# A change to a kernel

A Trainium2 kernel in Tile for eight cores. Each change is traced through the code before it is run; then its result is given, and at the end why.

## The inputs

From the reference program:

~~~python
D_MODEL = 1024
BATCH = 1
SEQ = 2048
DEPTH = 1
CHUNK = 64
SB_BLOCK = 128
PLE_DIM = 256
MIX_WIDTH = D_MODEL
SB_WIDTH = MIX_WIDTH // 2
ML_WIDTH = MIX_WIDTH - SB_WIDTH
SB_HEADS = 8
SB_HEAD_DIM = SB_WIDTH // SB_HEADS
ML_HEADS = 4
ML_HEAD_DIM = ML_WIDTH // ML_HEADS
CONV_K = 4
EPS = 1e-6
SPLIT_SIZES = (SB_WIDTH, SB_WIDTH, SB_WIDTH, SB_WIDTH, ML_WIDTH, ML_WIDTH, ML_WIDTH, ML_WIDTH, ML_WIDTH, ML_HEADS, ML_HEADS)
N_IN = 4 * SB_WIDTH + 5 * ML_WIDTH + 2 * ML_HEADS
kernel_name = 'hybrid_stickbreaking_mlstm_block'
_drawn_inputs = setup_float32
def setup_float32(seed: int = 0) -> dict:
    key = jax.random.key(0)
    ks = jax.random.split(key, 15)
    nrm = jax.random.normal
    f32 = jnp.float32
    return {
        'x': nrm(ks[0], (BATCH, SEQ, D_MODEL), f32),
        'p': nrm(ks[1], (DEPTH, BATCH, SEQ, PLE_DIM), f32),
        'pre_norm_w': 1.0 + 0.05 * nrm(ks[2], (DEPTH, D_MODEL), f32),
        'w_in': nrm(ks[3], (DEPTH, D_MODEL, N_IN), f32) * D_MODEL ** -0.5,
        'ml_conv_w': nrm(ks[4], (DEPTH, CONV_K, 2 * ML_WIDTH), f32) * CONV_K ** -0.5,
        'ml_conv_b': 0.02 * nrm(ks[5], (DEPTH, 2 * ML_WIDTH), f32),
        'ml_i_bias': 0.1 * nrm(ks[6], (DEPTH, ML_HEADS), f32),
        'ml_f_bias': jnp.linspace(3.0, 6.0, ML_HEADS, dtype=f32)[None, :] + 0.01 * nrm(ks[7], (DEPTH, ML_HEADS), f32),
        'sb_norm_w': 1.0 + 0.05 * nrm(ks[8], (DEPTH, SB_WIDTH), f32),
        'ml_norm_w': 1.0 + 0.05 * nrm(ks[9], (DEPTH, ML_WIDTH), f32),
        'w_out': nrm(ks[10], (DEPTH, MIX_WIDTH, D_MODEL), f32) * MIX_WIDTH ** -0.5,
        'post_norm_w': 1.0 + 0.05 * nrm(ks[11], (DEPTH, D_MODEL), f32),
        'ple_w_up': nrm(ks[12], (DEPTH, PLE_DIM, D_MODEL), f32) * PLE_DIM ** -0.5,
        'ple_w_gate': nrm(ks[13], (DEPTH, D_MODEL, D_MODEL), f32) * D_MODEL ** -0.5,
        'ple_b_gate': 0.02 * nrm(ks[14], (DEPTH, D_MODEL), f32),
    }
def setup_float32(seed=0):
    import zlib
    import numpy as np
    out = dict(_drawn_inputs(seed))
    spreads = {}
    factors = {'ml_conv_b': 5.754, 'ml_i_bias': 64.0, 'ple_b_gate': 22.889}
    for name, (base, spread) in spreads.items():
        noise = np.random.default_rng([zlib.crc32(name.encode()), seed]).standard_normal(out[name].shape)
        drawn = base * np.exp(spread * noise) if base else spread * noise
        out[name] = __import__('jax').numpy.asarray(drawn.astype(out[name].dtype))
    for name, factor in factors.items():
        out[name] = (out[name] * factor).astype(out[name].dtype)
    return out
def setup_inputs():
    return {k: jnp.asarray(v).astype(jnp.bfloat16) for k, v in setup_float32(0).items()}
~~~

## The kernel

This version passes the check below. Parts that the changes do not touch are left out, as marked.

~~~python
import math
from contextlib import ExitStack
import concourse.bass as bass
from concourse import mybir
from concourse.libnrt import PhysicalAddress, get_dma_mask_from_physical, logical_to_physical_core_id
AF = mybir.ActivationFunctionType
ALU = mybir.AluOpType
AX = mybir.AxisListType
F32 = mybir.dt.float32
BF = mybir.dt.bfloat16
FH = mybir.dt.float16
EPS = 1e-6
GROUPS = [list(range(8))]
NOSYNC = mybir.DependencyInfo(mybir.DependencyClass.NoSync, mybir.DependencyReason.DATA)
def input_shard_spec():
    return {}
class ActOrder:
    SETS = {AF.Tanh: 0, AF.Exp: 0, AF.Softplus: 1}
    def __init__(self, tc):
        self.tc, self.nc = tc, tc.nc
        self.prev, self.cur, self.which = [], [], None
    def __call__(self, out, in_, func, **kw):
        inst = self.nc.scalar.activation(out, in_, func, **kw)
        s = self.SETS.get(func)
        if s is None:
            return inst
        if s != self.which:
            self.prev, self.cur, self.which = self.cur, [], s
        for p in self.prev:
            self.tc.add_manual_dep(inst.ins, p.ins.name, NOSYNC, reason="act table order")
        self.cur.append(inst)
        return inst
def kernel(tc, ins, outs):
# ... lines 34 to 37 left out
    with ExitStack() as st:
        con = st.enter_context(tc.sbuf_pool(name="con", bufs=1))
        big = st.enter_context(tc.sbuf_pool(name="big", bufs=2))
        sb = st.enter_context(tc.sbuf_pool(name="sb", bufs=2))
        pj = st.enter_context(tc.psum_pool(name="pj", bufs=2))
        pz = st.enter_context(tc.psum_pool(name="pz", bufs=3))
        po_ = st.enter_context(tc.psum_pool(name="po", bufs=1))
        pm = st.enter_context(tc.psum_pool(name="pm", bufs=2))
        def bank(name):
            return pm.tile([128, 512], F32, tag="pm", name=name)
        def tbank(name):
            return pm.tile([128, 8, 128], BF, tag="pm", name=name)
        ENG = mybir.EngineType
        sched = tc.manual_schedule(engines={ENG.SP, ENG.Activation, ENG.DVE, ENG.Pool, ENG.PE})
        sched.__enter__()
        xt = {}
        fin = [con.tile([128, 1024], BF, name=f"fin{c}") for c in range(2)]
        def load_x(key, row):
            t = sb.tile([128, 1024], BF, tag="xt", bufs=4, name="xt")
            d = nc.sync.dma_start(out=t[:], in_=x[row, :])
            xt[key] = t
            return d
# ... lines 60 to 66 left out
        prew = con.tile([128, 8], BF, name="prew")
        with nc.allow_non_contiguous_dma(reason="small per-channel vector"):
            nc.scalar.dma_start(out=prew[:], in_=ins["pre_norm_w"][0].rearrange("(k p) -> p k", p=128))
        wqk = con.tile([128, 8, 128], BF, name="wqk")
        wml = con.tile([128, 8, 128], BF, name="wml")
        wt = con.tile([128, 8, 322], BF, name="wt")
        wif = con.tile([128, 8, 5], BF, name="wif")
        def wsl(dst, off, n):
            nc.sync.dma_start(out=dst, in_=w_in[:, bass.ds(off, n)].rearrange("(k p) c -> p k c", p=128))
# ... lines 76 to 85 left out
        convw = con.tile([128, 4], BF, name="convw")
        convb = con.tile([128, 1], BF, name="convb")
        ifb = con.tile([128, 2], BF, name="ifb")
# ... lines 89 to 95 left out
        warm = con.tile([128, 1], F32, name="warm")
        nc.vector.memset(warm[:], 0.0)
        act(warm[:], warm[:], AF.Tanh)
        mhalf = con.tile([128, 4], F32, name="mhalf")
        nc.vector.memset(mhalf[:], -0.5)
        idb = con.tile([128, 128], BF, name="idb")
        idf = con.tile([128, 128], F32, name="idf")
# ... lines 103 to 105 left out
        def rsqrt(ssq, n, w, tag="", bufs=2):
            p = ssq.shape[0]
            ms = sb.tile([p, w], F32, tag=f"ms{w}{tag}", name="ms", bufs=bufs)
            nc.vector.tensor_scalar(ms[:], ssq, 1.0 / n, EPS, op0=ALU.mult, op1=ALU.add)
            r = sb.tile([p, w], F32, tag=f"rs{w}{tag}", name="rs", bufs=bufs)
            nc.gpsimd.tensor_tensor(r[:], ms[:], mhalf[0:p, 0:w], ALU.pow)
            return r
        xL = [big.tile([128, 8, 512], BF, tag="xl", bufs=2, name=f"xL{e}") for e in range(2)]
        xG = big.tile([128, 8, 8, 128], BF, tag="xg", bufs=1, name="xG")
        def norm_a(t):
            junk = sb.tile([128, 1024], BF, tag="junk", bufs=1, name="junk")
            ssq = sb.tile([128, 1], F32, tag="ssq", bufs=3, name="ssq")
            act(junk[:], t[:], AF.Square, accum_out=ssq[:])
            return t, rsqrt(ssq[:], 1024, 1, "x", 3)
        def norm_b(tr):
            t, r = tr
            u = sb.tile([128, 1024], BF, tag="r1k", bufs=2, name="u")
            nc.vector.tensor_scalar(u[:], t[:], r[:], None, op0=ALU.mult)
            tp = tbank("tp")
            for k in range(8):
                nc.tensor.transpose(tp[:, k, :], u[:, 128 * k : 128 * k + 128], idb[:])
            return tp
        def warm_pe(n):
            for _ in range(n):
                w = pz.tile([128, 512], F32, tag="z", name="w")
                nc.tensor.matmul(w[:], fin[1][:, 0:128], fin[1][:, 0:512], start=True, stop=True)
        def norm_c(tp, dst):
            nc.vector.tensor_copy(dst, tp[:])
        def fold(w, n):
            for k in range(8):
                nc.vector.tensor_scalar(w[:, k, 0:n], w[:, k, 0:n], prewf[:, k : k + 1], None, op0=ALU.mult)
        qk = con.tile([128, 2048], BF, name="qk")
        dup = con.tile([128, 2048], BF, name="dup")
        mlT = con.tile([128, 2, 2048], BF, name="mlT")
        tok = con.tile([128, 16, 322], BF, name="tok")
        gif = con.tile([128, 2, 16], F32, name="gif")
        gz = con.tile([128, 16, 128], BF, name="gz")
        go = con.tile([128, 16, 64], BF, name="go")
        cT = con.tile([128, 16], F32, name="cT")
        eg = con.tile([128, 4, 16], F32, name="eg")
        DT = con.tile([128, 16, 128], BF, name="DT")
        msgS = [con.tile([128, 8, 64], BF, name=f"msgS{c}") for c in range(2)]
        rcvS = [con.tile([128, 8, 64], BF, name=f"rcvS{c}") for c in range(2)]
        msgM = [con.tile([128, 8, 33], F32, name=f"msgM{c}") for c in range(2)]
        rcvM = [con.tile([128, 8, 33], F32, name=f"rcvM{c}") for c in range(2)]
        def bf_view(m):
            return m[:].rearrange("p r f -> p (r f)").bitcast(BF).rearrange("p (r f) -> p r f", r=8)
        C32 = con.tile([128, 65], F32, name="C32")
        m0 = con.tile([1, 1], F32, name="m0")
        evac = {}
        def x_rhs(p, k):
            return xL[p // 3][:, k, :] if p in (0, 3) else xG[:, 4 * (p - 1) : 4 * p, k, :]
        def x_lhs(p, q, k):
            return xL[p // 3][:, k, 128 * q : 128 * q + 128] if p in (0, 3) else xG[:, 4 * (p - 1) + q, k, :]
        def tokens(p):
            for q in range(4):
                i = 4 * p + q
                ps = pj.tile([128, 512], F32, tag="pj", name="ps")
                for k in range(8):
                    nc.tensor.matmul(ps[:, 0:322], x_lhs(p, q, k), wt[:, k, :], start=(k == 0), stop=(k == 7))
                    if k == 3:
                        yield
                evac["t", i] = nc.vector.tensor_copy(tok[:, i, 0:320], ps[:, 0:320])
                nc.vector.tensor_tensor(gif[:, :, i], ps[:, 320:322], ifb[:], ALU.add)
                yield
        mine = sb.tile([128, 8, 128], BF, tag="t8", bufs=2, name="mine")
        aa, bb_ = {}, {}
        prewf = con.tile([128, 8], F32, name="prewf")
        tiles = [(xt[t], xL[0][:, :, 128 * t : 128 * t + 128]) for t in range(4)] + [(xt["own"], mine[:])]
        warm_pe(11)
        for step in range(7):
# ... lines 177 to 185 left out
        warm_pe(2)
        nc.vector.tensor_tensor(wt[:, :, 320:322], wif[:, :, 0:5:4], prewf[:].unsqueeze(2).to_broadcast([128, 8, 2]), ALU.mult)
        fold(wt, 320)
        tk0 = tokens(0)
        for _ in range(4):
            next(tk0)
        fold(wqk, 128)
        sched.__exit__(None, None, None)
        fold(wml, 128)
        with tc.collective(replica_groups=GROUPS, shared_outs=[xG[:]], sems=1) as cc:
            inc = cc.remote_dma_broadcast_einops(
                xG[:].rearrange("p r k t -> p r (k t)"), mine[:].rearrange("p k t -> p (k t)"),
                remote_sem=cc.sems[0], repeat="R p f -> S p R f")
            cc.wait_inc(cc.sems[0], inc, acquire=[xG[:]])
        def norm_T(t, dst):
            norm_c(norm_b(norm_a(t)), dst)
        mneg4 = con.tile([128, 4, 128], BF, name="mneg4")
        nc.gpsimd.memset(mneg4[:], 0.0)
        nc.gpsimd.affine_select(out=mneg4[:], in_=mneg4[:], pattern=[[0, 4], [1, 128]], compare_op=ALU.is_ge, fill=-30000.0, base=0, channel_multiplier=-1)
        mstr = con.tile([128, 128], BF, name="mstr")
        nc.gpsimd.memset(mstr[:], 0.0)
        nc.gpsimd.affine_select(out=mstr[:], in_=mstr[:], pattern=[[1, 128]], compare_op=ALU.is_gt, fill=-1e9, base=0, channel_multiplier=-1)
        all8 = con.tile([128, 128], FH, name="all8")
        nc.gpsimd.memset(all8[:], -8.0)
        tri8 = con.tile([128, 128], FH, name="tri8")
        nc.gpsimd.affine_select(out=tri8[:], in_=all8[:], pattern=[[-1, 128]], compare_op=ALU.is_ge, fill=0.0, base=0, channel_multiplier=1)
        sel = con.tile([96, 8], BF, name="sel")
        nc.gpsimd.memset(sel[:], 0.0)
        for g in range(3):
            nc.gpsimd.affine_select(out=sel[:], in_=sel[:], pattern=[[-1, 8]], compare_op=ALU.not_equal, fill=1.0, base=-32 * g, channel_multiplier=1)
        ones8 = con.tile([8, 128], F32, name="ones8")
        nc.vector.memset(ones8[:], 1.0)
        ones1b = con.tile([1, 128], BF, name="ones1b")
        nc.vector.memset(ones1b[:], 1.0)
        LNS = math.log(128 ** -0.5 / 4.0)
        xres = [con.tile([128, 1024], BF, name=f"xres{c}") for c in range(2)]
        ptok = [con.tile([128, 256], BF, name=f"ptok{c}") for c in range(2)]
        nwb = con.tile([128, 1024], BF, name="nwb")
        postw = con.tile([128, 1024], BF, name="postw")
        bg = con.tile([1, 1024], BF, name="bg")
        wu = con.tile([128, 2, 1024], BF, name="wu")
        SYNC = mybir.DependencyInfo(mybir.DependencyClass.Sync, mybir.DependencyReason.DATA)
        def late_loads():
            ds = []
            for c in range(2):
                ds.append(nc.sync.dma_start(out=xres[c][:], in_=x[bass.ds(c * 1024 + pid * 128, 128), :]))
                ds.append(nc.sync.dma_start(out=ptok[c][:], in_=ins["p"][0, 0][bass.ds(c * 1024 + pid * 128, 128), :]))
            ds.append(nc.sync.dma_start(out=wu[:], in_=ins["ple_w_up"][0].rearrange("(k p) c -> p k c", p=128)))
            for e, nm in enumerate(("sb_norm_w", "ml_norm_w")):
                ds.append(nc.sync.dma_start(out=nwb[:, 512 * e : 512 * e + 512], in_=ins[nm][0:1, :].to_broadcast([128, 512])))
            ds.append(nc.sync.dma_start(out=postw[:], in_=ins["post_norm_w"][0:1, :].to_broadcast([128, 1024])))
            ds.append(nc.sync.dma_start(out=bg[:], in_=ins["ple_b_gate"][0:1, :]))
        nc.gpsimd.memset(tok[:, :, 320:321], 1.0)
        nc.gpsimd.memset(C32[:], 0.0)
        nc.gpsimd.memset(m0[:], 0.0)
        rawprev = [None]
        copies = []
        def behind_copies(d):
            for c in copies:
                tc.add_manual_dep(d.ins, c.ins.name, NOSYNC, reason="queue order")
        def sb_features(p):
            ts_ = slice(512 * p, 512 * p + 512)
            ps = pj.tile([128, 512], F32, tag="pj", name="ps")
            for k in range(8):
                nc.tensor.matmul(ps[:], wqk[:, k, :], x_rhs(p, k), start=(k == 0), stop=(k == 7))
                if k == 3:
                    yield
            evac[p] = nc.scalar.copy(qk[:, ts_], ps[:])
            nc.sync.dma_start(out=dup[0:64, ts_], in_=qk[64:128, ts_])
            nc.sync.dma_start(out=dup[64:128, ts_], in_=qk[0:64, ts_])
            yield
        def ml_features(p):
            ts_ = slice(512 * p, 512 * p + 512)
            ps = pj.tile([128, 512], F32, tag="pj", name="ps")
            for k in range(8):
                nc.tensor.matmul(ps[:], wml[:, k, :], x_rhs(p, k), start=(k == 0), stop=(k == 7))
                if k == 3:
                    yield
            raw = sb.tile([128, 515], BF, tag="raw", name="raw")
            if p == 0:
                nc.gpsimd.memset(raw[:, 0:3], 0.0)
            else:
                nc.vector.tensor_copy(raw[:, 0:3], rawprev[0][:, 512:515])
            rawprev[0] = raw
            nc.scalar.copy(raw[:, 3:515], ps[:])
            acc = sb.tile([128, 512], F32, tag="acc", name="acc")
            nc.vector.tensor_scalar(acc[:], raw[:, 0:512], convw[:, 0:1], convb[:], op0=ALU.mult, op1=ALU.add)
            for j in range(1, 4):
                nc.vector.scalar_tensor_tensor(acc[:], raw[:, j : j + 512], convw[:, j : j + 1], acc[:], op0=ALU.mult, op1=ALU.add)
            accs[p] = acc
            yield
        accs = {}
        def ml_finish(p):
            ts_ = slice(512 * p, 512 * p + 512)
            acc = accs[p]
            sg = sb.tile([128, 512], BF, tag="sg", name="sg")
            act(sg[:], acc[:], AF.Tanh, scale=0.5)
            mlm = sb.tile([128, 512], BF, tag="mlm", name="mlm", bufs=1)
            nc.vector.scalar_tensor_tensor(mlm[:], sg[:], 1.0, acc[:], op0=ALU.add, op1=ALU.mult)
            gat = sb.tile([128, 8, 512], BF, tag="gat", name="gat")
            with tc.collective(replica_groups=GROUPS, shared_outs=[gat[:]], sems=1) as cc:
                inc = cc.remote_dma_broadcast_einops(gat[:], mlm[:], remote_sem=cc.sems[0], repeat="R p f -> S p R f")
                cc.wait_inc(cc.sems[0], inc, acquire=[gat[:]])
            gats[p] = gat
        gats = {}
        def ml_fetch(p):
            ts_, gat = slice(512 * p, 512 * p + 512), gats[p]
            copies.append(nc.sync.dma_start(out=mlT[:, :, ts_], in_=gat[:, bass.ds(head * 2, 2), :]))
        def tokens_act(p):
            g4 = slice(4 * p, 4 * p + 4)
            th = sb.tile([128, 4, 192], BF, tag="th", name="th")
            act(th[:], tok[:, g4, 64:256], AF.Tanh, scale=0.5)
            nc.gpsimd.tensor_scalar(go[:, g4, :], th[:, :, 0:64], 1.0, None, op0=ALU.add)
            nc.vector.scalar_tensor_tensor(gz[:, g4, :], th[:, :, 64:192], 1.0, tok[:, g4, 128:256], op0=ALU.add, op1=ALU.mult)
        def gates_pre(h):
            i8 = slice(8 * h, 8 * h + 8)
            tp = bank("tp")
            for g in range(2):
                nc.tensor.transpose(tp[0:8, 128 * g : 128 * g + 128], gif[:, g, i8], idf[:])
            sp = sb.tile([8, 128], F32, tag="sp8", name="sp", bufs=1)
            act(sp[:], tp[0:8, 128:256], AF.Softplus, scale=-1.0)
            ig = sb.tile([8, 128], F32, tag="ig", name="ig", bufs=1)
            nc.vector.tensor_copy(ig[:], tp[0:8, 0:128])
            return sp, ig
        def gates(h, sp, ig):
            i8 = slice(8 * h, 8 * h + 8)
            nB = sb.tile([8, 128], F32, tag="nB", name="nB", bufs=1)
            nc.vector.tensor_tensor_scan(nB[:], ones8[:], sp[:], 0.0, op0=ALU.mult, op1=ALU.add)
            trio = sb.tile([8, 3, 128], F32, tag="trio", name="trio", bufs=1)
            c = trio[:, 0, :]
            nc.vector.tensor_add(c, ig[:], nB[:])
            Mx = sb.tile([8, 128], F32, tag="Mx", name="Mx", bufs=1)
            nc.vector.tensor_tensor_scan(Mx[:], c, c, -1e30, op0=ALU.max, op1=ALU.max)
            yield
            rp = bank("rp")
            nc.tensor.transpose(rp[0:1, 0:8], Mx[:, 127:128], idf[0:8, 0:8])
            nc.tensor.transpose(rp[0:1, 8:16], nB[:, 127:128], idf[0:8, 0:8])
            yield
            rows = sb.tile([1, 2, 8], F32, tag="rows", name="rows", bufs=1)
            nc.vector.tensor_copy(rows[:].rearrange("p a b -> p (a b)"), rp[0:1, 0:16])
            mrow = sb.tile([1, 9], F32, tag="mrow", name="mrow", bufs=1)
            nc.vector.tensor_copy(mrow[:, 0:1], m0[:])
            nc.vector.tensor_tensor_scan(mrow[:, 1:9], rows[:, 0, :], rows[:, 1, :], m0[:], op0=ALU.max, op1=ALU.subtract)
            mn = sb.tile([1, 16], F32, tag="mn", name="mn", bufs=1)
# ... lines 330 to 336 left out
            mB = sb.tile([128, 17], F32, tag="mB", name="mB", bufs=1)
            nc.vector.tensor_copy(mB[:, 0:16], bp[:, 0:16])
            nc.vector.tensor_copy(mB[0:8, 16:17], bp[0:8, 16:17])
            N = trio[:, 1, :]
            nc.vector.tensor_scalar(N, Mx[:], mB[0:8, 16:17], None, op0=ALU.max)
            nc.vector.tensor_sub(trio[:, 2, :], nB[:], N)
            parts = []
            for nm, s0, mul, add in (("pN", N, -1.0, 0.0), ("pc", c, 1.0, LNS)):
                f = sb.tile([8, 128], F32, tag="f" + nm, name="f" + nm, bufs=1)
                nc.vector.tensor_scalar(f[:], s0, mul, add, op0=ALU.mult, op1=ALU.add)
                pp = sb.tile([96, 128], BF, tag=nm, name=nm, bufs=1)
                nc.gpsimd.memset(pp[:], 0.0)
                for g in range(3):
                    nc.vector.tensor_copy(pp[32 * g : 32 * g + 8, :], f[:])
                    if g < 2:
                        nc.vector.tensor_sub(f[:], f[:], pp[32 * g : 32 * g + 8, :])
                parts.append(pp)
            yield
            cp = bank("cp")
            for g in range(3):
                nc.tensor.transpose(cp[:, 8 * g : 8 * g + 8], trio[:, g, :], idf[0:8, 0:8])
            yield
            nc.vector.tensor_scalar(cT[:, i8], cp[:, 0:8], LNS, None, op0=ALU.add)
            ev = sb.tile([128, 4, 8], F32, tag="ev", name="ev", bufs=1)
            nc.vector.tensor_sub(ev[:, 0, :], mB[:, 0:8], cp[:, 8:16])
            nc.vector.tensor_copy(ev[:, 1, :], cp[:, 16:24])
            nc.vector.tensor_sub(ev[:, 2, :], cT[:, i8], mB[:, 8:16])
            nc.vector.tensor_sub(ev[:, 3, :], mB[:, 0:8], mB[:, 8:16])
            act(eg[:, :, i8], ev[:], AF.Exp)
            for g in range(2):
                dp = bank("dp")
                nc.tensor.matmul(dp[:], idb[:], mneg4[:].rearrange("p a b -> p (a b)"), start=True, stop=False)
                for j in range(4):
                    i = 4 * g + j
                    js = slice(128 * j, 128 * j + 128)
                    nc.tensor.matmul(dp[:, js], sel[:, i : i + 1].to_broadcast([96, 128]), parts[0][:], start=False, stop=False)
                    nc.tensor.matmul(dp[:, js], parts[1][:], sel[:, i : i + 1].to_broadcast([96, 128]), start=False, stop=(j == 3))
                act(DT[:, 8 * h + 4 * g : 8 * h + 4 * g + 4, :].rearrange("p a b -> p (a b)"), dp[:], AF.Exp)
                yield
        def ml_group(g, m):
            i4 = slice(4 * g, 4 * g + 4)
            q4 = slice((4 * g) % 8, (4 * g) % 8 + 4)
            t0 = 512 * g
            qT = lambda j: mlT[:, 0, t0 + 128 * j : t0 + 128 * j + 128]
            kT = lambda j: mlT[:, 1, t0 + 128 * j : t0 + 128 * j + 128]
            tp = tbank("tp")
            for j in range(4):
                nc.tensor.transpose(tp[:, j, :], kT(j), idb[:])
            kt = sb.tile([128, 4, 128], BF, tag="kt", name="kt", bufs=1)
            nc.scalar.copy(kt[:], tp[:, 0:4, :])
            yield
            s = bank("s")
            for j in range(4):
                nc.tensor.matmul(s[:, 128 * j : 128 * j + 128], kT(j), qT(j), start=True, stop=True)
            yield
            W = sb.tile([128, 4, 128], BF, tag="W", name="W", bufs=1)
            nc.vector.tensor_mul(W[:].rearrange("p a b -> p (a b)"), s[:], DT[:, i4, :].rearrange("p a b -> p (a b)"))
            vw = sb.tile([128, 4, 65], BF, tag="vw", name="vw", bufs=1)
            nc.gpsimd.tensor_tensor(vw[:], tok[:, i4, 256:321], eg[:, 2, i4].unsqueeze(2).to_broadcast([128, 4, 65]), ALU.mult)
            yield
            cp = bank("cp")
            for j in range(4):
                nc.tensor.matmul(cp[:, 65 * j : 65 * j + 65], kt[:, j, :], vw[:, j, :], start=True, stop=True)
            yield
            Cb = sb.tile([128, 4, 65], BF, tag="Cb", name="Cb", bufs=1)
            for j in range(4):
                i = 4 * g + j
                nc.vector.tensor_copy(Cb[:, j, :], C32[:])
                nc.vector.scalar_tensor_tensor(C32[:], C32[:], eg[:, 3, i : i + 1], cp[:, 65 * j : 65 * j + 65], op0=ALU.mult, op1=ALU.add)
            yield
            ni = bank("ni")
            for j in range(4):
                nc.tensor.matmul(ni[:, 65 * j : 65 * j + 65], qT(j), Cb[:, j, :], start=True, stop=True)
            yield
            num = sb.tile([128, 4, 65], F32, tag="num", name="num", bufs=1)
            v4 = lambda b: b[:, 0:260].rearrange("p (a b) -> p a b", a=4)
            nc.vector.tensor_tensor(num[:], v4(ni), eg[:, 0, i4].unsqueeze(2).to_broadcast([128, 4, 65]), ALU.mult)
            n = bank("n")
            for j in range(4):
                nc.tensor.matmul(n[:, 65 * j : 65 * j + 65], W[:, j, :], tok[:, 4 * g + j, 256:321], start=True, stop=True)
            yield
            nc.vector.tensor_tensor(num[:], num[:], v4(n), ALU.add)
            den = sb.tile([128, 4], F32, tag="den", name="den", bufs=1)
            nc.vector.scalar_tensor_tensor(den[:], num[:, :, 64], -1.0, eg[:, 1, i4], op0=ALU.mult, op1=ALU.max)
            nc.vector.tensor_tensor(den[:], den[:], num[:, :, 64], ALU.max)
            rd = sb.tile([128, 4], F32, tag="rd", name="rd", bufs=1)
            nc.vector.reciprocal(rd[:], den[:])
            hg = sb.tile([128, 4, 64], F32, tag="hg", name="hg", bufs=1)
            nc.vector.tensor_tensor(hg[:], go[:, i4, :], rd[:].unsqueeze(2).to_broadcast([128, 4, 64]), ALU.mult)
            hh = sb.tile([128, 4, 64], F32, tag="hh", name="hh", bufs=1)
            nc.vector.tensor_tensor(hh[:], num[:, :, 0:64], hg[:], ALU.mult)
            nc.vector.tensor_tensor(hg[:], hh[:], hh[:], ALU.mult)
            nc.vector.tensor_reduce(m[:, q4, 32:33], hg[:], AX.X, ALU.add)
            nc.vector.tensor_tensor(bf_view(m)[:, q4, 0:64], hh[:], gz[:, i4, 64:128], ALU.mult)
            yield
        def zpair(s, b, last):
            zs = []
            for bb in (b, b - 1):
                c0 = 128 * max(0, bb - 4 * s)
                z = pz.tile([128, 512], F32, tag="z", name="z")
                if bb >= 4 * s:
                    nc.tensor.matmul(z[:, c0 : c0 + 128], idb[:], mstr[:], start=True, stop=False)
                zs.append((bb, c0, z))
            for e, (bb, c0, z) in enumerate(zs):
                ks = slice(128 * bb, 128 * bb + 128)
                diag = bb >= 4 * s
                for c1, c2 in ((c0 + 128, 512), (c0, c0 + 128)) if diag else ((0, 512),):
                    if c1 == c2:
                        continue
                    qs = slice(512 * s + c1, 512 * s + c2)
                    lh, rh = (dup[0:64, ks], qk[0:64, qs]) if e == 0 else (qk[64:128, ks], dup[64:128, qs])
                    nc.tensor.matmul(z[:, c1:c2], lh, rh, start=not diag, stop=last and c1 in (0, c0))
            return zs
        def sb_keep(s):
            spt = sb.tile([128, 12 + 4 * (s % 2), 512], FH, tag=f"spt{s % 2}", name="spt", bufs=1)
            kept[s] = spt
            nc.gpsimd.memset(spt[:, 4 * s + 3, 256:384], 0.0)
            for b in range(4 * s + 3, 0, -2):
                for bb, c0, z in zpair(s, b, True):
                    act(spt[:, bb, c0:512], z[:, c0:512], AF.Softplus, scale=0.125)
                yield
        def sb_attend(s, m):
            spt = kept[s]
            o = po_.tile([128, 4, 64], F32, tag="o", name="o")
            R = None
            def weigh(todo):
                for bb, c0, aT in todo:
                    for j in range(c0 // 128, 4):
                        nc.tensor.matmul(o[:, j, :], aT[:, 128 * j : 128 * j + 128], tok[:, bb, 0:64], start=(bb == 4 * s + 3), stop=(bb == 0 and j == 3))
            before = []
            for b in range(4 * s + 3, 0, -2):
                now = []
                for bb, c0, z in zpair(s, b, False):
                    r0 = min(512, c0 + 128) if bb >= 4 * s else 0
                    if bb == 4 * s + 2:
                        R = spt[:, bb + 1, :]
                    elif bb < 4 * s + 2:
                        Rn = sb.tile([128, 512], FH, tag="R", bufs=3, name="R")
                        nc.vector.tensor_tensor(Rn[:, r0:512], spt[:, bb + 1, r0:512], R[:, r0:512], ALU.add)
                        if bb >= 4 * s:
                            nc.vector.memset(Rn[:, r0 - 128 : r0], 0.0)
                        R = Rn[:]
                    if bb < 4 * s + 3:
                        nc.tensor.matmul(z[:, r0:512], all8[:], R[:, r0:512], start=False, stop=False)
                    nc.tensor.matmul(z[:, c0:512], tri8[:], spt[:, bb, c0:512], start=False, stop=True)
                    aT = sb.tile([128, 512], BF, tag="aT", bufs=4, name="aT")
                    act(aT[:, c0:512], z[:, c0:512], AF.Exp, scale=0.125)
                    now.append((bb, c0, aT))
                    if bb == b:
                        yield
                weigh(before)
                before = now
                yield
            weigh(before)
            i4 = slice(4 * s, 4 * s + 4)
            q4 = slice((4 * s) % 8, (4 * s) % 8 + 4)
            sq = sb.tile([128, 4, 64], F32, tag="on", name="sq", bufs=1)
            act(sq[:], o[:], AF.Square)
            ssq = sb.tile([128, 4], F32, tag="ssq4", name="ssq", bufs=1)
            nc.vector.tensor_reduce(ssq[:].unsqueeze(2), sq[:], AX.X, ALU.add)
            r = rsqrt(ssq[:], 64, 4, "s")
            on = sb.tile([128, 4, 64], F32, tag="on", name="on", bufs=1)
            nc.vector.tensor_tensor(on[:], o[:], r[:].unsqueeze(2).to_broadcast([128, 4, 64]), ALU.mult)
            nc.vector.tensor_tensor(m[:, q4, :], on[:], gz[:, i4, 0:64], ALU.mult)
            yield
        kept = {}
        def exchange(src, dst):
            with tc.collective(replica_groups=GROUPS, shared_outs=[dst[:]], sems=1) as cc:
                inc = cc.remote_dma_broadcast_einops(dst[:], src[:], remote_sem=cc.sems[0], rearrange="R p S f -> S p R f")
                cc.wait_inc(cc.sems[0], inc, acquire=[dst[:]])
        pT = [con.tile([128, 2, 128], BF, name=f"pT{c}") for c in range(2)]
        def ple_T(c):
            tp = tbank("tp")
            for k in range(2):
                nc.tensor.transpose(tp[:, k, :], ptok[c][:, 128 * k : 128 * k + 128], idb[:])
            nc.vector.tensor_scalar(pT[c][:], tp[:, 0:2, :], 0.5, None, op0=ALU.mult)
        late = {}
        def tail_ml(c):
            wo = late["wom"]
            y = rcvM[c]
            sq = sb.tile([128, 4], F32, tag="sq4", name="sq4")
            yq = y[:].rearrange("p (h two) f -> p h two f", two=2)
            nc.vector.tensor_add(sq[:], yq[:, :, 0, 32], yq[:, :, 1, 32])
            r4 = rsqrt(sq[:], 512, 4, "t")
            yn = sb.tile([128, 4, 128], BF, tag="yn", name="yn", bufs=1)
            for h in range(4):
                nc.vector.scalar_tensor_tensor(
                    yn[:, h, :].rearrange("p (two f) -> p two f", two=2), bf_view(y)[:, 2 * h : 2 * h + 2, 0:64], r4[:, h : h + 1],
                    nwb[:, 512 + 128 * h : 640 + 128 * h].rearrange("p (two f) -> p two f", two=2), op0=ALU.mult, op1=ALU.mult)
            yT = sb.tile([128, 4, 128], BF, tag="yT", name="yT", bufs=1)
            tp = tbank("tp")
            for k in range(4):
                nc.tensor.transpose(tp[:, k, :], yn[:, k, :], idb[:])
            nc.scalar.copy(yT[:], tp[:, 0:4])
            yield
            po = [pj.tile([128, 512], F32, tag="pj", name="po") for _ in range(2)]
            for h in range(2):
                for k in range(4):
                    nc.tensor.matmul(po[h][:], yT[:, k, :], wo[:, k, 512 * h : 512 * h + 512], start=(k == 0), stop=False)
                yield
            pos[c] = po
        pos = {}
        def tail(c):
            po, wo = pos[c], late["wos"]
            yn = sb.tile([128, 512], BF, tag="yn", name="yn", bufs=1)
            nc.vector.tensor_mul(yn[:], rcvS[c][:].rearrange("p r f -> p (r f)"), nwb[:, 0:512])
            yT = sb.tile([128, 4, 128], BF, tag="yT", name="yT", bufs=1)
            tp = tbank("tp")
            for k in range(4):
                nc.tensor.transpose(tp[:, k, :], yn[:, 128 * k : 128 * k + 128], idb[:])
            nc.vector.tensor_copy(yT[:], tp[:, 0:4])
            yield
            ssq = sb.tile([128, 2], F32, tag="ssqo", name="ssqo")
            for h in range(2):
                for k in range(4):
                    nc.tensor.matmul(po[h][:], yT[:, k, :], wo[:, k, 512 * h : 512 * h + 512], start=False, stop=(k == 3))
                junk = sb.tile([128, 1024], BF, tag="junk", bufs=1, name="junk")
                act(junk[:, 0:512], po[h][:], AF.Square, accum_out=ssq[:, h : h + 1])
                yield
            s1 = sb.tile([128, 1], F32, tag="s1", name="s1")
            nc.vector.tensor_add(s1[:], ssq[:, 0:1], ssq[:, 1:2])
            r = rsqrt(s1[:], 1024, 1, "t")
            hfs[c] = hf = [sb.tile([128, 512], F32, tag="xt", bufs=4, name="hf") for _ in range(2)]
            hb = sb.tile([128, 1024], BF, tag="r1k", bufs=2, name="hb")
            hTs[c] = hT = sb.tile([128, 8, 128], BF, tag="t8", bufs=2, name="hT")
            tp = tbank("tp")
            for h in range(2):
                hs = slice(512 * h, 512 * h + 512)
                pn = sb.tile([128, 512], F32, tag="acc", name="pn")
                nc.vector.scalar_tensor_tensor(pn[:], po[h][:], r[:], postw[:, hs], op0=ALU.mult, op1=ALU.mult)
                nc.vector.tensor_add(hb[:, hs], pn[:], xres[c][:, hs])
                nc.gpsimd.tensor_add(hf[h][:], pn[:], xres[c][:, hs])
                for k in range(4):
                    nc.tensor.transpose(tp[:, 4 * h + k, :], hb[:, 512 * h + 128 * k : 512 * h + 128 * k + 128], idb[:])
                nc.scalar.copy(hT[:, 4 * h : 4 * h + 4], tp[:, 4 * h : 4 * h + 4])
                yield
        hfs, hTs = {}, {}
        def tail_gate(c):
            hf, hT = hfs[c], hTs[c]
            for hs in PIECES[c]:
                h, w, lo = hs.start // 512, hs.stop - hs.start, slice(hs.start % 512, hs.start % 512 + hs.stop - hs.start)
                pu = pz.tile([128, 512], F32, tag="z", name="pu") if c else pj.tile([128, 512], F32, tag="pj", name="pu")
                for k in range(2):
                    nc.tensor.matmul(pu[:, 0:w], pT[c][:, k, :], wu[:, k, hs], start=(k == 0), stop=(k == 1))
                yield
                pg = pj.tile([128, 512], F32, tag="pj", name="pg")
                nc.tensor.matmul(pg[:, 0:w], ones1b[:], bg[:, hs], start=True, stop=False)
                for k in range(8):
                    nc.tensor.matmul(pg[:, 0:w], hT[:, k, :], late[f"wg{h}"][:, k, lo], start=False, stop=(k == 7))
                g = sb.tile([128, 512], BF, tag="sg", name="g")
                act(g[:, 0:w], pg[:, 0:w], AF.Tanh, scale=0.5)
                t = sb.tile([128, 512], F32, tag="acc", name="t")
                nc.vector.scalar_tensor_tensor(t[:, 0:w], g[:, 0:w], 1.0, pu[:, 0:w], op0=ALU.add, op1=ALU.mult)
                nc.vector.tensor_add(fin[c][:, hs], t[:, 0:w], hf[h][:, lo])
                yield
        def output_all(c):
            for h in range(2):
                hs = slice(512 * h, 512 * h + 512)
                og = sb.tile([128, 8, 512], BF, tag="gat", name="og")
                with tc.collective(replica_groups=GROUPS, shared_outs=[og[:]], sems=1) as cc:
                    inc = cc.remote_dma_broadcast_einops(og[:], fin[c][:, hs], remote_sem=cc.sems[0], repeat="R p f -> S p R f")
                    cc.wait_inc(cc.sems[0], inc, acquire=[og[:]])
                nc.sync.dma_start(out=out[0, 1024 * c : 1024 * c + 1024, hs].rearrange("(r p) f -> p r f", p=128), in_=og[:])
        PIECES = ((slice(0, 512), slice(512, 1024)), (slice(0, 512), slice(512, 768), slice(768, 1024)))
        def output_rank0(c):
            pieces = PIECES[c]
            bufs = [sb.tile([128, 8, 512], BF, tag="gat", name="og") for _ in range(2)]
            og = [bufs[hs.start // 512][:, :, hs.start % 512 : hs.start % 512 + hs.stop - hs.start] for hs in pieces]
            rows = out[0, 1024 * c : 1024 * c + 1024, :]
            with tc.collective(replica_groups=GROUPS, shared_outs=[o[:] for o in bufs], sems=len(pieces)) as cc:
                for arm in tc.SwitchCoreId([mybir.EngineType.Pool]):
                    rank = arm.logical % 8
                    root = logical_to_physical_core_id(arm.logical - rank, arm.node_id_4, trn_type="TRN2")
                    mask = lambda phys: get_dma_mask_from_physical(phys, root)
                    if rank:
                        to = PhysicalAddress.from_phys(root, node_id=arm.node_id_4)
                        for o, sem, hs in zip(og, cc.sems, pieces):
                            cc.remote_dma(o[:, rank, :], fin[c][:, hs], remote_sem=sem, pid=to.pnc, routing_id=to.rid, dma_engine_mask=mask(arm.pa.phys))
                    else:
                        total = 0
                        for r in range(1, 8):
                            total += bin(mask(logical_to_physical_core_id(arm.logical + r, arm.node_id_4, trn_type="TRN2"))).count("1")
                        cc.wait_entry_barrier(synchronizes=[o[:] for o in bufs])
                        for o, sem, hs in zip(og, cc.sems, pieces):
                            nc.gpsimd.dma_start(out=rows[0:128, hs], in_=fin[c][:, hs])
                            cc.wait_inc(sem, total, acquire=[o])
                            nc.gpsimd.dma_start(out=rows[128:1024, hs].rearrange("(r p) f -> p r f", p=128), in_=o[:, 1:8, :])
        def load_wo_ml():
            late["wom"] = t = big.tile([128, 4, 1024], BF, tag="xl", bufs=2, name="wom")
            behind_copies(nc.sync.dma_start(out=t[:], in_=ins["w_out"][0][512:1024, :].rearrange("(k p) c -> p k c", p=128)))
        def load_wg(h, dst):
            behind_copies(nc.sync.dma_start(out=dst, in_=ins["ple_w_gate"][0][:, 512 * h : 512 * h + 512].rearrange("(k p) c -> p k c", p=128)))
            late[f"wg{h}"] = dst
        def load_wo_sb_wg():
            t = big.tile([128, 2, 4096], BF, tag="xg", bufs=1, name="wosg")
            late["wos"] = t[:, 0, :].rearrange("p (k c) -> p k c", k=4)
            behind_copies(nc.sync.dma_start(out=late["wos"], in_=ins["w_out"][0][0:512, :].rearrange("(k p) c -> p k c", p=128)))
            load_wg(0, t[:, 1, :].rearrange("p (k c) -> p k c", k=8))
        def load_wg1():
            t = big.tile([128, 8, 512], BF, tag="xl", bufs=2, name="wg1")
            load_wg(1, t[:])
        def chain(*gens):
            for g in gens:
                yield from g() if callable(g) else g
        def call(f, *a):
            f(*a)
            return
            yield
        def run(main, *others):
            owed = [0.0] * len(others)
            for _ in main:
                for e, (g, rate) in enumerate(others):
                    owed[e] += rate
                    while owed[e] > 0.999:
                        owed[e] -= 1.0
                        next(g, None)
        for t in range(12, 16):
            d = load_x(t, slice(128 * t, 128 * t + 128))
            tc.add_manual_dep(d.ins, evac["t", 1].ins.name, SYNC, reason="late load")
        with tc.manual_schedule(engines={ENG.PE, ENG.Pool, ENG.SP}):
            def last_tiles():
                for t in range(12, 16):
                    norm_T(xt[t], xL[1][:, :, 128 * (t - 12) : 128 * (t - 11)])
                    yield
            run(tk0)
            tokens_act(0)
            run(chain(sb_features(0), ml_features(0), sb_features(1)))
            late_loads()
            ml_finish(0)
            keep = chain(sb_keep(0), sb_keep(1))
            lt = last_tiles()
            bulk = chain(tokens(1), ml_features(1))
            run(bulk, (chain(iter([0]), keep), 0.8), (lt, 0.5))
            run(chain(keep, lt))
            gp = gates_pre(0)
            ml_finish(1)
            load_wo_ml()
            ml_fetch(0)
            tokens_act(1)
            nc.gpsimd.tensor_scalar(nwb[:, 0:512], nwb[:, 0:512], 0.5, None, op0=ALU.mult)
            nc.gpsimd.tensor_scalar(nwb[:, 512:1024], nwb[:, 512:1024], 0.25, None, op0=ALU.mult)
            bulk = chain(ml_features(2), call(ml_finish, 2), ml_features(3), call(ml_fetch, 1), call(ml_finish, 3), sb_features(2), sb_features(3))
            lat = chain(gates(0, *gp), ml_group(0, msgM[0]), ml_group(1, msgM[0]), call(exchange, msgM[0], rcvM[0]))
            run(chain(sb_attend(0, msgS[0]), sb_attend(1, msgS[0])), (bulk, 0.8), (lat, 0.8))
            exchange(msgS[0], rcvS[0])
            run(bulk, (lat, 1))
            ml_fetch(2)
            ml_fetch(3)
            for c in range(2):
                ple_T(c)
            keep = chain(sb_keep(2), sb_keep(3))
            run(chain(tokens(2), call(load_wo_sb_wg), tokens(3)), (keep, 0.9), (lat, 1.2))
            run(chain(keep, lat))
            load_wg1()
            gp = gates_pre(1)
            tokens_act(2)
            tokens_act(3)
            lat = chain(gates(1, *gp), ml_group(2, msgM[1]), ml_group(3, msgM[1]), call(exchange, msgM[1], rcvM[1]))
            tl = chain(iter([0, 0, 0]), tail_ml(0), chain(lambda: tail(0)), chain(lambda: tail_gate(0)))
            run(chain(sb_attend(2, msgS[1]), sb_attend(3, msgS[1])), (lat, 1), (tl, 1))
            run(chain(tl, lat))
            exchange(msgS[1], rcvS[1])
            output_all(0)
            run(chain(tail_ml(1)))
            warm_pe(8)
            run(chain(tail(1), chain(lambda: tail_gate(1))))
        output_rank0(1)
~~~

## The check

Each version is built for the chip and then run in the instruction-level simulator with its race detector on. The run must end, and the outputs must be finite and agree with the reference within bounds. A version can fail by a data race, a semaphore race, a deadlock, NaN or inf, wrong values, a read of memory that it has not written, or a refusal by the build. The simulator fills memory that was never written with NaN and refuses most reads of bytes that still belong to an earlier tile. Tile gives a tile its slot at its first write; tiles of one tag take their slots in the order in which the code first writes them, while other ready work may be reordered; a deadlock over slots is found when the kernel is built.

## Change 1, to the kernel above

~~~diff
--- before.py
+++ after.py
@@ -190,8 +190,8 @@
         for _ in range(4):
             next(tk0)
         fold(wqk, 128)
+        fold(wml, 128)
         sched.__exit__(None, None, None)
-        fold(wml, 128)
         with tc.collective(replica_groups=GROUPS, shared_outs=[xG[:]], sems=1) as cc:
             inc = cc.remote_dma_broadcast_einops(
                 xG[:].rearrange("p r k t -> p r (k t)"), mine[:].rearrange("p k t -> p (k t)"),
@@ -215,6 +215,9 @@
             nc.gpsimd.affine_select(out=sel[:], in_=sel[:], pattern=[[-1, 8]], compare_op=ALU.not_equal, fill=1.0, base=-32 * g, channel_multiplier=1)
         ones8 = con.tile([8, 128], F32, name="ones8")
         nc.vector.memset(ones8[:], 1.0)
+        split = {nm: con.tile([96, 128], BF, name=nm) for nm in ("pN", "pc")}
+        for t in split.values():
+            nc.gpsimd.memset(t[:], 0.0)
         ones1b = con.tile([1, 128], BF, name="ones1b")
         nc.vector.memset(ones1b[:], 1.0)
         LNS = math.log(128 ** -0.5 / 4.0)
@@ -280,7 +283,7 @@
             acc = accs[p]
             sg = sb.tile([128, 512], BF, tag="sg", name="sg")
             act(sg[:], acc[:], AF.Tanh, scale=0.5)
-            mlm = sb.tile([128, 512], BF, tag="mlm", name="mlm", bufs=1)
+            mlm = sb.tile([128, 512], BF, tag="mlm", name="mlm", bufs=2)
             nc.vector.scalar_tensor_tensor(mlm[:], sg[:], 1.0, acc[:], op0=ALU.add, op1=ALU.mult)
             gat = sb.tile([128, 8, 512], BF, tag="gat", name="gat")
             with tc.collective(replica_groups=GROUPS, shared_outs=[gat[:]], sems=1) as cc:
@@ -293,10 +296,10 @@
             copies.append(nc.sync.dma_start(out=mlT[:, :, ts_], in_=gat[:, bass.ds(head * 2, 2), :]))
         def tokens_act(p):
             g4 = slice(4 * p, 4 * p + 4)
-            th = sb.tile([128, 4, 192], BF, tag="th", name="th")
-            act(th[:], tok[:, g4, 64:256], AF.Tanh, scale=0.5)
-            nc.gpsimd.tensor_scalar(go[:, g4, :], th[:, :, 0:64], 1.0, None, op0=ALU.add)
-            nc.vector.scalar_tensor_tensor(gz[:, g4, :], th[:, :, 64:192], 1.0, tok[:, g4, 128:256], op0=ALU.add, op1=ALU.mult)
+            th = sb.tile([128, 4, 128], BF, tag="th", name="th")
+            act(go[:, g4, :], tok[:, g4, 64:128], AF.Tanh, scale=0.5)
+            act(th[:], tok[:, g4, 128:256], AF.Tanh, scale=0.5)
+            nc.vector.scalar_tensor_tensor(gz[:, g4, :], th[:], 1.0, tok[:, g4, 128:256], op0=ALU.add, op1=ALU.mult)
         def gates_pre(h):
             i8 = slice(8 * h, 8 * h + 8)
             tp = bank("tp")
@@ -317,6 +320,7 @@
             Mx = sb.tile([8, 128], F32, tag="Mx", name="Mx", bufs=1)
             nc.vector.tensor_tensor_scan(Mx[:], c, c, -1e30, op0=ALU.max, op1=ALU.max)
             yield
+            yield
             rp = bank("rp")
             nc.tensor.transpose(rp[0:1, 0:8], Mx[:, 127:128], idf[0:8, 0:8])
             nc.tensor.transpose(rp[0:1, 8:16], nB[:, 127:128], idf[0:8, 0:8])
@@ -344,17 +348,18 @@
             for nm, s0, mul, add in (("pN", N, -1.0, 0.0), ("pc", c, 1.0, LNS)):
                 f = sb.tile([8, 128], F32, tag="f" + nm, name="f" + nm, bufs=1)
                 nc.vector.tensor_scalar(f[:], s0, mul, add, op0=ALU.mult, op1=ALU.add)
-                pp = sb.tile([96, 128], BF, tag=nm, name=nm, bufs=1)
-                nc.gpsimd.memset(pp[:], 0.0)
+                pp = split[nm]
                 for g in range(3):
                     nc.vector.tensor_copy(pp[32 * g : 32 * g + 8, :], f[:])
                     if g < 2:
                         nc.vector.tensor_sub(f[:], f[:], pp[32 * g : 32 * g + 8, :])
                 parts.append(pp)
             yield
+            yield
             cp = bank("cp")
             for g in range(3):
                 nc.tensor.transpose(cp[:, 8 * g : 8 * g + 8], trio[:, g, :], idf[0:8, 0:8])
+            yield
             yield
             nc.vector.tensor_scalar(cT[:, i8], cp[:, 0:8], LNS, None, op0=ALU.add)
             ev = sb.tile([128, 4, 8], F32, tag="ev", name="ev", bufs=1)
@@ -392,11 +397,12 @@
             W = sb.tile([128, 4, 128], BF, tag="W", name="W", bufs=1)
             nc.vector.tensor_mul(W[:].rearrange("p a b -> p (a b)"), s[:], DT[:, i4, :].rearrange("p a b -> p (a b)"))
             vw = sb.tile([128, 4, 65], BF, tag="vw", name="vw", bufs=1)
-            nc.gpsimd.tensor_tensor(vw[:], tok[:, i4, 256:321], eg[:, 2, i4].unsqueeze(2).to_broadcast([128, 4, 65]), ALU.mult)
+            nc.vector.tensor_tensor(vw[:], tok[:, i4, 256:321], eg[:, 2, i4].unsqueeze(2).to_broadcast([128, 4, 65]), ALU.mult)
             yield
             cp = bank("cp")
             for j in range(4):
                 nc.tensor.matmul(cp[:, 65 * j : 65 * j + 65], kt[:, j, :], vw[:, j, :], start=True, stop=True)
+            yield
             yield
             Cb = sb.tile([128, 4, 65], BF, tag="Cb", name="Cb", bufs=1)
             for j in range(4):
@@ -422,7 +428,7 @@
             rd = sb.tile([128, 4], F32, tag="rd", name="rd", bufs=1)
             nc.vector.reciprocal(rd[:], den[:])
             hg = sb.tile([128, 4, 64], F32, tag="hg", name="hg", bufs=1)
-            nc.vector.tensor_tensor(hg[:], go[:, i4, :], rd[:].unsqueeze(2).to_broadcast([128, 4, 64]), ALU.mult)
+            nc.vector.scalar_tensor_tensor(hg[:], go[:, i4, :], 1.0, rd[:].unsqueeze(2).to_broadcast([128, 4, 64]), op0=ALU.add, op1=ALU.mult)
             hh = sb.tile([128, 4, 64], F32, tag="hh", name="hh", bufs=1)
             nc.vector.tensor_tensor(hh[:], num[:, :, 0:64], hg[:], ALU.mult)
             nc.vector.tensor_tensor(hg[:], hh[:], hh[:], ALU.mult)
@@ -553,41 +559,60 @@
                 junk = sb.tile([128, 1024], BF, tag="junk", bufs=1, name="junk")
                 act(junk[:, 0:512], po[h][:], AF.Square, accum_out=ssq[:, h : h + 1])
                 yield
+            pns = []
+            for h in range(2):
+                pn = sb.tile([128, 512], F32, tag="acc", name="pn")
+                nc.vector.tensor_tensor(pn[:], po[h][:], postw[:, 512 * h : 512 * h + 512], ALU.mult)
+                pns.append(pn)
             s1 = sb.tile([128, 1], F32, tag="s1", name="s1")
             nc.vector.tensor_add(s1[:], ssq[:, 0:1], ssq[:, 1:2])
             r = rsqrt(s1[:], 1024, 1, "t")
-            hfs[c] = hf = [sb.tile([128, 512], F32, tag="xt", bufs=4, name="hf") for _ in range(2)]
-            hb = sb.tile([128, 1024], BF, tag="r1k", bufs=2, name="hb")
+            yield
+            yield
+            hbs[c] = hb = sb.tile([128, 1024], BF, tag="r1k", bufs=2, name="hb")
             hTs[c] = hT = sb.tile([128, 8, 128], BF, tag="t8", bufs=2, name="hT")
+            if c:
+                gate_up(c)
             tp = tbank("tp")
             for h in range(2):
                 hs = slice(512 * h, 512 * h + 512)
-                pn = sb.tile([128, 512], F32, tag="acc", name="pn")
-                nc.vector.scalar_tensor_tensor(pn[:], po[h][:], r[:], postw[:, hs], op0=ALU.mult, op1=ALU.mult)
-                nc.vector.tensor_add(hb[:, hs], pn[:], xres[c][:, hs])
-                nc.gpsimd.tensor_add(hf[h][:], pn[:], xres[c][:, hs])
+                nc.vector.scalar_tensor_tensor(hb[:, hs], pns[h][:], r[:], xres[c][:, hs], op0=ALU.mult, op1=ALU.add)
                 for k in range(4):
                     nc.tensor.transpose(tp[:, 4 * h + k, :], hb[:, 512 * h + 128 * k : 512 * h + 128 * k + 128], idb[:])
                 nc.scalar.copy(hT[:, 4 * h : 4 * h + 4], tp[:, 4 * h : 4 * h + 4])
                 yield
-        hfs, hTs = {}, {}
+        hbs, hTs, pus = {}, {}, {}
+        def gate_up(c):
+            pus[c] = []
+            for h in range(2):
+                hs = slice(512 * h, 512 * h + 512)
+                pu = pz.tile([128, 512], F32, tag="z", name="pu")
+                for k in range(2):
+                    nc.tensor.matmul(pu[:], pT[c][:, k, :], wu[:, k, hs], start=(k == 0), stop=(k == 1))
+                pus[c].append(pu)
         def tail_gate(c):
-            hf, hT = hfs[c], hTs[c]
+            hb, hT = hbs[c], hTs[c]
             for hs in PIECES[c]:
                 h, w, lo = hs.start // 512, hs.stop - hs.start, slice(hs.start % 512, hs.start % 512 + hs.stop - hs.start)
-                pu = pz.tile([128, 512], F32, tag="z", name="pu") if c else pj.tile([128, 512], F32, tag="pj", name="pu")
-                for k in range(2):
-                    nc.tensor.matmul(pu[:, 0:w], pT[c][:, k, :], wu[:, k, hs], start=(k == 0), stop=(k == 1))
-                yield
+                if c:
+                    pu = pus[c][h][:, lo]
+                else:
+                    pu = pj.tile([128, 512], F32, tag="pj", name="pu")
+                    for k in range(2):
+                        nc.tensor.matmul(pu[:], pT[c][:, k, :], wu[:, k, hs], start=(k == 0), stop=(k == 1))
+                    pu = pu[:]
+                    yield
                 pg = pj.tile([128, 512], F32, tag="pj", name="pg")
                 nc.tensor.matmul(pg[:, 0:w], ones1b[:], bg[:, hs], start=True, stop=False)
                 for k in range(8):
                     nc.tensor.matmul(pg[:, 0:w], hT[:, k, :], late[f"wg{h}"][:, k, lo], start=False, stop=(k == 7))
+                    if k == 3 and not c:
+                        yield
                 g = sb.tile([128, 512], BF, tag="sg", name="g")
                 act(g[:, 0:w], pg[:, 0:w], AF.Tanh, scale=0.5)
                 t = sb.tile([128, 512], F32, tag="acc", name="t")
-                nc.vector.scalar_tensor_tensor(t[:, 0:w], g[:, 0:w], 1.0, pu[:, 0:w], op0=ALU.add, op1=ALU.mult)
-                nc.vector.tensor_add(fin[c][:, hs], t[:, 0:w], hf[h][:, lo])
+                nc.vector.scalar_tensor_tensor(t[:, 0:w], g[:, 0:w], 1.0, pu, op0=ALU.add, op1=ALU.mult)
+                nc.vector.tensor_add(fin[c][:, hs], t[:, 0:w], hb[:, hs])
                 yield
         def output_all(c):
             for h in range(2):
@@ -663,10 +688,10 @@
             run(chain(sb_features(0), ml_features(0), sb_features(1)))
             late_loads()
             ml_finish(0)
-            keep = chain(sb_keep(0), sb_keep(1))
-            lt = last_tiles()
+            keep = chain(iter([0]), sb_keep(0), sb_keep(1))
+            lt = chain(iter([0, 0, 0]), last_tiles())
             bulk = chain(tokens(1), ml_features(1))
-            run(bulk, (chain(iter([0]), keep), 0.8), (lt, 0.5))
+            run(bulk, (keep, 0.8), (lt, 0.6))
             run(chain(keep, lt))
             gp = gates_pre(0)
             ml_finish(1)
@@ -689,15 +714,11 @@
             run(chain(keep, lat))
             load_wg1()
             gp = gates_pre(1)
-            tokens_act(2)
-            tokens_act(3)
-            lat = chain(gates(1, *gp), ml_group(2, msgM[1]), ml_group(3, msgM[1]), call(exchange, msgM[1], rcvM[1]))
-            tl = chain(iter([0, 0, 0]), tail_ml(0), chain(lambda: tail(0)), chain(lambda: tail_gate(0)))
-            run(chain(sb_attend(2, msgS[1]), sb_attend(3, msgS[1])), (lat, 1), (tl, 1))
-            run(chain(tl, lat))
+            lat = chain(gates(1, *gp), ml_group(2, msgM[1]), ml_group(3, msgM[1]), call(exchange, msgM[1], rcvM[1]), iter([0, 0]), chain(lambda: tl), chain(lambda: tail_ml(1)))
+            tl = chain(iter([0] * 3), call(tokens_act, 2), iter([0] * 2), call(tokens_act, 3), iter([0]), tail_ml(0), chain(lambda: tail(0)), chain(lambda: tail_gate(0)), call(output_all, 0))
+            run(chain(sb_attend(2, msgS[1]), sb_attend(3, msgS[1])), (lat, 1.1), (tl, 1))
             exchange(msgS[1], rcvS[1])
-            output_all(0)
-            run(chain(tail_ml(1)))
+            run(lat)
             warm_pe(8)
             run(chain(tail(1), chain(lambda: tail_gate(1))))
         output_rank0(1)
~~~

### Trace

1. The hunks in order.
   - `fold(wml, 128)` moves inside the first manual schedule.
   - `split` makes two `con` tiles [96,128] BF ("pN", "pc"), each zeroed by Pool.
   - `mlm` goes to two slots.
   - `tokens_act` writes raw tanh into `go`, and `th` shrinks to [128,4,128].
   - `gates` and `ml_group` get extra yields; `gates` writes into `split`.
   - `vw` moves from Pool to DVE.
   - `hg` adds the 1.0.
   - `tail` takes two "acc" tiles `pns`, drops `hf`, and keeps `hb` as the residual.
   - `gate_up` takes two "z" banks for c=1.
   - `tail_gate` reads `pus`, with an added yield at k==3 for c=0.
   - The rates for `keep` and `lt` change.
   - The last phase puts `tokens_act(2)`, `tokens_act(3)` and `output_all(0)` in `tl`, and `tl` and `tail_ml(1)` in `lat`.

2. `fold(wml, 128)`. Can DVE, now in program order there, wait for something later? The fold needs `wml` and `prewf`. The loads are in left-out lines, but the old fold stood one line below, with no load between. It is last in the scheduled DVE order, so nothing in that block queues behind it. Closed.

3. `split`. Would two tiles share one slot of `con`, which has `bufs=1`? `fin`, `msgS` and `rcvM` are made in comprehensions with distinct `name=` values in the same pool, and both members live together; distinct names therefore give distinct slots. Are rows outside 32g..32g+7 defined? The memset covers all 96 rows, and each `gates` call rewrites only rows 0-7, 32-39 and 64-71, completely. In the second call the rewrite is a WAR against the `dp` matmuls of `gates(0)`, traced earlier and on the same named tile, so Tile orders it. Zero rows stay zero.

4. Space. `mlm` adds 1024 bytes per partition. `th` falls from 1536 to 1024 bytes in two slots, minus 1024. `split` replaces two 256-byte tiles. The "xt" tag still has its four slots from `load_x`. No growth results.

5. `go` and `hg`. Old: bf16(1 + th) times rd. New: `go` = tanh in bf16, then `(go + 1.0) * rd` in one DVE instruction, which computes in fp32. Column 64:128 of `tok` is what `th[:, :, 0:64]` held, and 128:256 is what `th[:, :, 64:192]` held. The only printed reader of `go` is `hg`. Values agree or improve. `vw` on DVE has two SBUF inputs starting at partition 0, hence one quadrant, and BF output in SBUF: legal.

6. Is `go`/`gz` for blocks 8..15 now read before `tokens_act(2)` or `tokens_act(3)` is traced? `tl` yields 0,0,0; its fourth `next` runs `tokens_act(2)` (`call` returns without yielding) and its sixth runs `tokens_act(3)`. In `run`, `tl` advances once per main trip, so these fall in trips 4 and 6. `lat` at 1.1 takes about 1.1n steps in n trips. The printed part of `gates` has 9 yields (left-out lines can only add), and `ml_group` yields 8 times before the step holding `hg`; the first `go` read is at step 18 or later, trip 17 or so. `sb_attend(2)` has 6 pairs with 2 yields each and reads `gz` on trip 13. Both come after the writers.

7. Shared generator. `lat` holds `chain(lambda: tl)` while `run` also steps `tl`. Does re-entry occur? `run` calls `next` on one at a time, and a suspended generator may be advanced from either place. `tl` is bound before the lambda is called. Yields of `tl`: 6 zeros, 3 in `tail_ml(0)`, 7 in `tail(0)`, 6 in `tail_gate(0)`: 22; `output_all(0)` runs on the 23rd step. Main has 13 + 17 = 30 trips, so `tl` ends at trip 23. `lat` reaches `tail_ml(1)` at step 30 at the earliest, after 9 + 18 + 2 yields. In any case `yield from` exhausts `tl` first.

8. The "pj" slots, two. `tail_ml(0)` takes both as `po`; the last reads are the two Square activations and the two `pns` products, traced before `tail_gate(0)` asks for `pu` and `pg`. `tail_ml(1)` follows all of that by step 7. `sb_attend` uses pz and po only. For c=1, `pu` is in pz, so `pg` alone rotates in pj. No holder needs a PE instruction behind the requester.

9. The "pm" slots, two, with PE in program order. `tail` holds `tp` over a yield and needs later transposes; `lat` steps come between. Can `lat` demand two? Each printed `lat` bank is fully written and its reader traced before the next bank: `s` before `cp`, `cp` before `ni`, `ni` before `n`. The wider gap for `cp` only delays tracing. One slot for `tail` and one rotating for `lat` suffices. Left-out lines of `gates` are not judged.

10. The "acc" slots, two. `pns` takes both. Between their write and the two `hb` instructions no `ml_features` remains, and `t` of `tail_gate` comes after both are read. `sb_attend`, `gates` and `ml_group` use no "acc" tile. Closed by program order: `tail(0)` and `tail_gate(0)` are chained, and so are `tail(1)` and its gate.

11. `gate_up(1)` takes two "z" banks of three after all attention and `warm_pe(8)`; those tiles free without later PE work. Pieces map to `pus[1][0][:, 0:512]`, `[1][:, 0:256]` and `[1][:, 256:512]`, with widths 512, 256, 256 matching `t[:, 0:w]`. Each DVE use has one PSUM tensor, as the Trainium skill's PSUM page demands. Reads by DVE and ACT of `po` share a bank; Tile serializes them.

12. Numbers. `hb` = po·postw·r + xres, same algebra, with the residual rounded to bf16 instead of fp32. The relative error is about 2^-9 and the output `fin` is bf16 anyway. This could matter only under a very tight bound.

13. Collectives. `output_all(0)` may now precede `exchange(msgM[1], ...)`, and the latter may precede or follow `exchange(msgS[1], ...)`. Every core traces the same order, and each send stands before its own wait. Could a Pool wait block what another core must send? `fin[0]` needs only work traced earlier, the `rsqrt` and PE work in `tl` included; the later Pool `rsqrt` of `sb_attend(3)` feeds msgS only. No cycle. "gat" tiles: `ml_fetch(2)` and `ml_fetch(3)` are traced long before, and the SP output DMAs precede `output_rank0` as before.

14. ACT set order. The last Softplus is in `gates_pre(1)`; the moved Tanh calls follow it and share set 0 with Exp, so manual dependencies still point backwards.

15. First phase rates. `bulk` has 10 yields; `lt` at 0.6 gets 6 steps, three of them zeros, and `run(chain(keep, lt))` finishes the tiles before `sb_features(3)` reads `xL[1]`. With two `mlm` slots each send still reads its own tile. In the second phase `ml_fetch(1)` is at `bulk` step 5, before `ml_group(1)`, which now comes later still.

16. Weighing. No fault was found. The riskiest new accesses are the `go`/`gz` reads after the move into `tl`; `call(tokens_act, 2)` at trip 4 and `call(tokens_act, 3)` at trip 6 close them. What remains is the earlier collective and the bf16 residual. The forecast is a pass.

Verdict before the run: it passes the check (chance of passing: 83 in 100).

### Result

The version passed the check.

## Why change 1 passed

A near version read memory that it had not written, or went out of bounds:

~~~text
concourse.bass_interp.WorkerFailure: Worker process crashed during simulation: 1 (exit code 1), 2 (exit code 1), 3 (exit code 1), 4 (exit code 1), 5 (exit code 1), 6 (exit code 1), 7 (exit code 1), 8 (exit code 1)
Worker 1 raised RuntimeError: Attempt to read data for sbuf tensor xL1_169 (id: 25) accessed memory that's partially uninitialized
(The other workers' errors are in this exception's `raised`, and on stderr.)
~~~

From that version to this one:

~~~diff
--- before.py
+++ after.py
@@ -191,6 +191,6 @@
             next(tk0)
         fold(wqk, 128)
+        fold(wml, 128)
         sched.__exit__(None, None, None)
-        fold(wml, 128)
         with tc.collective(replica_groups=GROUPS, shared_outs=[xG[:]], sems=1) as cc:
             inc = cc.remote_dma_broadcast_einops(
@@ -689,8 +689,8 @@
             late_loads()
             ml_finish(0)
-            keep = chain(sb_keep(0), sb_keep(1))
-            lt = last_tiles()
+            keep = chain(iter([0]), sb_keep(0), sb_keep(1))
+            lt = chain(iter([0, 0, 0]), last_tiles())
             bulk = chain(tokens(1), ml_features(1))
-            run(bulk, (chain(iter([0]), keep), 0.8), (chain(iter([0, 0, 0]), lt), 0.6))
+            run(bulk, (keep, 0.8), (lt, 0.6))
             run(chain(keep, lt))
             gp = gates_pre(0)
@@ -715,9 +715,9 @@
             load_wg1()
             gp = gates_pre(1)
-            lat = chain(gates(1, *gp), ml_group(2, msgM[1]), ml_group(3, msgM[1]), call(exchange, msgM[1], rcvM[1]))
-            tl = chain(iter([0] * 3), call(tokens_act, 2), iter([0] * 2), call(tokens_act, 3), iter([0]), tail_ml(0), chain(lambda: tail(0)), chain(lambda: tail_gate(0)), call(output_all, 0), chain(lambda: tail_ml(1)))
+            lat = chain(gates(1, *gp), ml_group(2, msgM[1]), ml_group(3, msgM[1]), call(exchange, msgM[1], rcvM[1]), iter([0, 0]), chain(lambda: tl), chain(lambda: tail_ml(1)))
+            tl = chain(iter([0] * 3), call(tokens_act, 2), iter([0] * 2), call(tokens_act, 3), iter([0]), tail_ml(0), chain(lambda: tail(0)), chain(lambda: tail_gate(0)), call(output_all, 0))
             run(chain(sb_attend(2, msgS[1]), sb_attend(3, msgS[1])), (lat, 1.1), (tl, 1))
             exchange(msgS[1], rcvS[1])
-            run(chain(tl, lat))
+            run(lat)
             warm_pe(8)
             run(chain(tail(1), chain(lambda: tail_gate(1))))
~~~

The easiest place to break was `lt`. `bulk` yields 10 times (8 in `tokens(1)`, 2 in `ml_features(1)`), so a rate of 0.6 gives `lt` 6 steps: three zeros and three tiles. The fourth tile must come from `run(chain(keep, lt))`. It does, because `lt = chain(iter([0, 0, 0]), last_tiles())` is the generator handed to `run` itself, and the name keeps it alive while suspended.

The near version handed over a temporary, `(chain(iter([0, 0, 0]), lt), 0.6)`. When `run` returned, that wrapper was suspended inside `yield from` on `lt`. Discarding it closes the wrapper, and closing passes to `lt`. This is Python's generator rule, not a skill page's. The later `run(chain(keep, lt))` then found `lt` finished, so `norm_T` for tile 15 was never traced and columns 384:512 of `xL[1]` stayed unwritten. The message, `xL1_169` "partially uninitialized", fits; the reader is likely `ml_features(3)`, the first to use `xL[1]`.

The kernel before change 1 wrapped `keep` the same way. There 8 steps (one zero, 6 yields, one to finish) exhausted it, and `lt` was unwrapped.

Not run: the near version's `tl` also traced `tail_ml(1)` at step 23, before `lat` reached the exchange into `rcvM[1]`. Moving it into `lat` removes that.

On a chip. No chip run of this version is shown, and a pass in the simulator leaves that open.

The trace in hindsight. The forecast was right. One statement is false: step 1 says that the rates for `keep` and `lt` change, but `keep` stays at 0.8, with its leading zero moved into the named generator; of the two only `lt` changes rate, from 0.5 to 0.6. The forecast does not rest on it. Step 15 decided it: 6 steps, "three of them zeros", with `run(chain(keep, lt))` completing the tiles; the recount agrees. It did not ask whether a suspended generator survives the end of `run`, which is the difference that the message reports, and it named `sb_features(3)` although `ml_features(3)` reads `xL[1]` earlier. Step 7's counts also hold: 22 yields in `tl`, 30 trips, `tail_ml(1)` not before step 30 of `lat`. Steps 6, 7 and 9 rest partly on the left-out part of `gates`; step 2 on left-out loads. The pass settles the doubts in step 16: the bf16 residual stays within the bounds, and the earlier collective does not hang in the simulator.

To carry over. Where a change paces a generator through a temporary wrapper and later resumes the inner one, count whether the wrapper is exhausted when it is dropped; if it is still suspended in `yield from`, the inner generator is closed and its remaining instructions are never traced.
